# A change to a kernel

A Trainium2 kernel in raw Bass. Each change is traced through the code before it is run; then its result is given, and at the end why.

## The inputs

From the reference program:

~~~python
D_MODEL = 1024
BATCH = 1
SEQ = 1024
DEPTH = 2
DEC_BATCH = 8
DEC_SEQ = 8
PAST_LEN = 8192
PAGE_SIZE = 128
GLA_HEADS = 4
GLA_DK = 32
GLA_DV = 64
GLA_WIDTH = GLA_HEADS * GLA_DV
GLA_LOWRANK = 16
GLA_GATE_TAU = 16.0
GLA_CHUNK = 32
LRU_WIDTH = 256
LRU_BLOCKS = 4
LRU_BLOCK_W = LRU_WIDTH // LRU_BLOCKS
CONV_WIDTH = 4
LRU_C = 8.0
MLA_HEADS = 8
MLA_NOPE = 64
MLA_ROPE = 32
MLA_V = 64
MLA_WIDTH = MLA_HEADS * MLA_V
MLA_Q_LORA = 256
MLA_KV_LORA = 128
ROPE_THETA = 10000.0
ATTN_Q_BLOCK = 128
MIX_WIDTH = GLA_WIDTH + LRU_WIDTH + MLA_WIDTH
D_FF = -(-8 * D_MODEL // (3 * 256)) * 256
DEEPNORM_ALPHA = (2.0 * DEPTH) ** 0.25
DEEPNORM_BETA = (8.0 * DEPTH) ** -0.25
IN_SIZES = (GLA_HEADS * GLA_DK, GLA_HEADS * GLA_DK, GLA_WIDTH, GLA_WIDTH, GLA_LOWRANK,
            LRU_WIDTH, LRU_WIDTH, MLA_Q_LORA, MLA_KV_LORA, MLA_ROPE)
IN_COLS = sum(IN_SIZES)
kernel_name = 'hybrid_gla_rglru_mla_deepnorm_adaln_step'
~~~

The reference program's inputs, by name, type and shape:

~~~text
x_prompt: float32 [1, 1024, 1024]
x_sample: float32 [8, 8, 1024]
c_prompt: float32 [1, 1024]
c_sample: float32 [8, 1024]
state_gla: float32 [2, 8, 4, 32, 64]
state_lru: float32 [2, 8, 256]
state_conv: float32 [2, 8, 3, 256]
cache_ckv: float32 [2, 640, 128, 128]
cache_krope: float32 [2, 640, 128, 32]
page_table: int32 [8, 64]
ln_in_g: float32 [1024]
ln_in_b: float32 [1024]
w_ada: float32 [2, 1024, 6144]
b_ada: float32 [2, 6144]
w_in: float32 [2, 1024, 1712]
gla_w_gate: float32 [2, 16, 128]
gla_b_gate: float32 [2, 128]
gla_norm_g: float32 [2, 64]
lru_conv_w: float32 [2, 4, 256]
lru_conv_b: float32 [2, 256]
lru_w_a: float32 [2, 4, 64, 64]
lru_b_a: float32 [2, 256]
lru_w_x: float32 [2, 4, 64, 64]
lru_b_x: float32 [2, 256]
lru_lambda: float32 [2, 256]
mla_q_norm_g: float32 [2, 256]
mla_w_uq: float32 [2, 256, 8, 96]
mla_kv_norm_g: float32 [2, 128]
mla_w_uk: float32 [2, 128, 8, 64]
mla_w_uv: float32 [2, 128, 8, 64]
w_out: float32 [2, 1024, 1024]
ln1_g: float32 [2, 1024]
ln1_b: float32 [2, 1024]
ffn_w_gu: float32 [2, 1024, 5632]
ffn_w_down: float32 [2, 2816, 1024]
ln2_g: float32 [2, 1024]
ln2_b: float32 [2, 1024]
~~~

## The kernel

This version passes the check below. Parts that the changes do not touch are left out, as marked.

~~~python
from contextlib import ExitStack
import numpy as np
import concourse.bass as bass
from concourse import mybir
F32 = mybir.dt.float32
BF16 = mybir.dt.bfloat16
F32R = mybir.dt.float32r
I32 = mybir.dt.int32
ALU = mybir.AluOpType
ACT = mybir.ActivationFunctionType
AX = mybir.AxisListType
P = 128
# ... lines 13 to 18 stand in the diff
T = TP + TS
NBLK = 9
SMP = NBLK - 1
GROUPS = [(0, 384), (384, 384), (768, 320)]
PAST, PAGE = 8192, 128
H_GLA, DK, DV = 4, 32, 64
LOWRANK = 16
TAU = 16.0
GC = 32
# ... lines 28 to 41 left out
CA = 512
CB = LOWRANK + QL + L + ROPE
B_DQ, B_KV, B_KR = LOWRANK, LOWRANK + QL, LOWRANK + QL + L
Q_ADA, Q_LN1G, Q_LN1B, Q_LN2G, Q_LN2B = 0, 48, 56, 64, 72
# ... lines 46 to 52 stand in the diff
    return P if blk < SMP else TS
def constants(n_phys):
    c = np.zeros((P, C_N), np.float32)
# ... lines 56 to 59 left out
        same = t[:, None] // ch == t[None, :] // ch
# ... lines 61 to 79 left out
    for b in range(NBLK):
        n = rows(b)
        c[:n, C_RT + b * 32:C_RT + b * 32 + HALF] = cos[b * P:b * P + n]
        c[:n, C_RT + b * 32 + HALF:C_RT + b * 32 + 32] = sin[b * P:b * P + n]
    c[64:96, C_RC:C_RC + T] = np.concatenate([cos.T, cos.T])
# ... lines 85 to 90 stand in the diff
def build(nc, a, out, n_phys):
    ctx = ExitStack()
    with ctx:
        base0 = -(-nc.sbuf_base // 64) * 64
        def at(name, off, shape, dt=F32):
            return nc.alloc_sbuf_tensor_at(name, shape, dt, offset=base0 + off)[:]
        o_xt, o_ht, o_c = 0, KD * T * 4, 2 * KD * T * 4
        XT = at("xT", o_xt, [P, KD, T])
        HT = at("hT", o_ht, [P, KD, T])
        CST = at("consts", o_c, [P, C_N])
# ... lines 101 to 104 left out
        CTT = at("cT", o, [P, KD, 9]); o += up(KD * 36)
        ADA = at("adaT", o, [P, 48, 9]); o += up(48 * 36)
        PRM = at("params", o, [P, Q_N]); o += up(Q_N * 4)
# ... lines 108 to 115 left out
        TMPF = at("ffn_sample_tmp", o, [P, 2, TS]); o += up(2 * TS * 4)
# ... lines 117 to 126 left out
        TOKA = at("gv_gg", o, [P, NBLK, CA]); o += up(NBLK * CA * 4)
# ... lines 128 to 130 left out
        end = nc.sbuf_usable_end - base0
# ... lines 132 to 136 left out
        PSUM = ctx.enter_context(nc.psum_tensor("psum", [P, 8, 512], F32))
        def bank(i, n=1):
            return PSUM[:, i:i + n, :].rearrange("p b x -> p (b x)")
# ... lines 140 to 143 left out
        def sem(name):
            s = held[-1].enter_context(nc.semaphore(name))
            taken.append(s.num)
            return s
# ... lines 148 to 171 left out
        def bc(ap, n):
            return ap.unsqueeze(len(ap.shape)).to_broadcast(list(ap.shape) + [n])
# ... lines 174 to 212 left out
        def ln_back(g_col, b_col, src, name, modulate=None):
# ... lines 214 to 240 left out
                def _(act):
                    ln_rows(None, None, act, src, tr, st, sq, nm, None)
                    act.wait_ge(xd, 1)
                    back(act, 0, lambda o, i, s, b: act.activation(o, i, ACT.Identity, bias=b, scale=s))
                    if modulate is not None:
                        act.wait_ge(ed, len(gg) // 2)
                        act.wait_ge(ea, len(gg) // 2)
                        for c in range(0, KD, 2):
                            modulate_prompt(act, c, *modulate)
# ... lines 250 to 279 left out
        def residual(eng, lk, done, tmp, ps, c, n, gate):
            t0, w = GROUPS[n]
            wp = min(t0 + w, TP) - t0
            ins = eng.scalar_tensor_tensor(XT[:, c, t0:t0 + wp], ps[:, 0:wp], ADA[:, gate + c, 0:1],
                                           XT[:, c, t0:t0 + wp], ALU.mult, ALU.add)
            if wp < w:
                tmp = tmp[:, c % 2, :]
                lk(eng.tensor_tensor(tmp.rearrange("p (b t) -> p b t", b=SB),
                                     ps[:, wp:w].rearrange("p (b t) -> p b t", b=SB),
                                     bc(ADA[:, gate + c, 1:9], ST), ALU.mult))
                ins = eng.tensor_tensor(XT[:, c, TP:T], XT[:, c, TP:T], tmp, ALU.add)
            ins.then_inc(done, 1)
        def three_passes(pe, o, wh, wl, xh, xl, first, last):
            wh, wl, xh, xl = (v.bitcast(F32R) for v in (wh, wl, xh, xl))
# ... lines 294 to 346 stand in the diff
            items = [("T", m, n) for m in range(6) for n in range(3)]
            items += [("A", b, 0) for b in range(NBLK)] + [("B", b, 0) for b in range(NBLK)]
            s_wi, s_p = [sem(f"w_in_{x}_in") for x in "012345AB"], sem("params_in")
            with nc.Block() as block:
                @block.sync
                def _(sp):
                    for m in range(6):
                        sp.dma_start(WT[:, :, m * P:m * P + P], of("w_in_T")[:, :, m * P:m * P + P]).then_inc(s_wi[m], 16)
                    sp.dma_start(WA, of("w_in_A")).then_inc(s_wi[6], 16)
# ... lines 356 to 361 stand in the diff
                        if kind == "T" and n == 0:
                            pe.wait_ge(s_wi[i], 16)
# ... lines 364 to 409 left out
                def _(act):
                    read(act, 0)
                @block.vector
                def _(dve):
                    read(dve, 1)
                @block.gpsimd
                def _(pool):
                    pool.memset(LXP[:, :, 0:3], 0.0)
        o = r2
        XC = at("xc", o, [P, 2, T]); o += up(2 * T * 4)
# ... lines 420 to 423 left out
        WLRU = at("w_lru", o, [P, 2, 2, P]); o += up(4 * P * 4)
# ... lines 425 to 431 left out
        def stage_lru():
            s_in, s_st, s_out = sem("lru_weights_in"), sem("conv_state_placed"), sem("lru_stored")
            s_xc, s_g, s_r, s_sp, s_l, s_e = (sem(x) for x in (
# ... lines 435 to 446 stand in the diff
                    sp.wait_ge(s_out, 32)
                @block.gpsimd
                def _(pool):
                    pool.wait_ge(s_in, 48)
# ... lines 451 to 459 left out
                    for c in range(2):
                        pool.wait_ge(s_r, 4 * (c + 1) + 2 * (c + 1))
# ... lines 462 to 478 stand in the diff
                    lk = chain(act, "lru_act")
                    lk(act.activation(SPL[:, 0, :], PRM[:, Q_LAM:Q_LAM + 2], ACT.Abs))
# ... lines 481 to 490 stand in the diff
                        act.wait_ge(s_l, c + 1)
                        act.activation(LA[:, c], LR[:, c], ACT.Exp, scale=-1.0).then_inc(s_e, 1)
                        act.wait_ge(s_e, 2 * c + 1)
                        act.activation(LR[:, c], LR[:, c], ACT.Tanh).then_inc(s_e, 1)
                    for c in range(2):
                        act.wait_ge(s_f, c + 1)
                        act.activation(LF[:, c], LF[:, c], ACT.Sqrt).then_inc(s_sq, 1)
                    act.activation(LG[:, 0], LG[:, 0], ACT.Gelu_apprx_tanh).then_inc(s_ge, 1)
                    act.activation(LG[:, 1], LG[:, 1], ACT.Gelu_apprx_tanh).then_inc(s_ge, 1)
# ... lines 500 to 505 stand in the diff
                    lk(dve.tensor_scalar(SP8, SP8, LRU_C, None, ALU.mult))
# ... lines 507 to 551 left out
        GB = at("log_forget", o, [P, NBLK, P]); o += up(NBLK * P * 4)
        GX = at("gla_tmp", o, [P, NBLK, H_GLA * DV]); o += up(NBLK * 256 * 4)
        OG = at("gla_o", o, [P, NBLK, H_GLA * DV]); o += up(NBLK * 256 * 4)
        EX = at("gla_exps", o, [P, 5, P]); o += up(5 * P * 4)
        EG = at("gla_chunk_decay", o, [P, 2, 8]); o += up(64)
        QB = at("gla_q_blocks", o, [P, H_GLA, P]); o += up(512 * 4)
        KP = at("gla_k_prime", o, [P, P]); o += up(512)
        Q2 = at("gla_q_inter", o, [P, P]); o += up(512)
        K2 = at("gla_k_inter", o, [P, P]); o += up(512)
# ... lines 561 to 563 left out
        UM = at("gla_update", o, [P, 2, 256]); o += up(2048)
        Q2M = at("gla_q_by_seq", o, [P, SB, TS]); o += up(SB * TS * 4)
        K2M = at("gla_k_by_seq", o, [TS, SB, P]); o += up(SB * P * 4)
# ... lines 567 to 571 left out
        assert o <= end, (o, end)
        def stage_gla():
# ... lines 574 to 584 stand in the diff
                    sp.dma_start(WG, of("gla_w_gate")).then_inc(s_in, 16)
                    sp.dma_start(BG, of("gla_b_gate")).then_inc(s_in, 16)
                    sp.dma_start(GN, of("gla_norm_g").partition_broadcast(P)).then_inc(s_in, 16)
                    sp.wait_ge(s_z, 2)
# ... lines 589 to 594 stand in the diff
                        sp.dma_start(of("gla_prompt")[b, :], SR[b, 0, DV * h:DV * h + DV]).then_inc(s_out, 16)
                        sp.dma_start(of("gla_sample")[b], SS0[b, :, DV * h:DV * h + DV]).then_inc(s_out, 16)
                    sp.wait_ge(s_out, 2 * H_GLA * 16)
                @block.gpsimd
                def _(pool):
                    lk = chain(pool, "gla_pool")
                    pool.memset(QB, 0.0).then_inc(s_z, 1)
                    pool.wait_ge(s_z, 1)
                    pool.memset(SS0, 0.0).then_inc(s_z, 1)
                    pool.wait_ge(s_z, 2)
                    lk(pool.memset(SR[:, 0, :], 0.0))
                    lk(pool.memset(GB[TS:P, SMP, :], 0.0))
                    lk(pool.memset(TOKA[TS:P, SMP, :], 0.0))
                    pool.memset(OG[TS:P, SMP, :], 0.0).then_inc(s_z, 1)
# ... lines 609 to 611 left out
                def _(pe):
                    pe.wait_ge(s_in, 48)
                    for blk in range(NBLK):
                        n = rows(blk)
                        if blk >= 2:
                            pe.wait_ge(s_gc, blk - 1)
# ... lines 618 to 624 stand in the diff
                    for blk in range(NBLK):
                        n, nch = rows(blk), chunks(blk)
                        cg, cl = (C_GP, C_LP) if blk < SMP else (C_GS, C_LS)
                        t0 = blk * P
                        if blk:
                            pe.wait_ge(s_f, blk)
                        pe.matmul(bank(0)[:, 0:2 * n + nch], GB[0:n, blk, :], CST[0:n, cg:cg + 2 * n + nch],
# ... lines 632 to 648 stand in the diff
                        for h in range(H_GLA):
# ... lines 650 to 655 stand in the diff
                                b = slice(GC * c, GC * c + GC)
                                ins = pe.matmul(bank(3)[b, 256:512], Q2[:, b], SR[:, c, :], start=False,
                                                stop=True, skip_group_check=True)
                        else:
                            pe.wait_ge(s_k2, 1)
                            for c in range(nch):
                                ins = pe.matmul(bank(3)[0:n, 256:512], Q2M[:, c, :], SS0[:, c, :], start=False,
# ... lines 663 to 680 stand in the diff
                    lk = chain(act, "gla_act")
                    for blk in range(NBLK):
                        n = rows(blk)
                        act.wait_ge(s_gt, blk + 1)
                        act.copy(GLT[:, blk % 2, 0:n], bank(blk % 2)[0:LOWRANK, 0:n]).then_inc(s_gc, 1)
                    act.wait_ge(s_gp, NBLK)
# ... lines 687 to 693 stand in the diff
                    act.activation(GX[:, :, 0:P], GX[:, :, 0:P], ACT.Ln, bias=1.0).then_inc(s_a, 1)
                    for blk in range(NBLK):
                        n, nch = rows(blk), chunks(blk)
                        if blk:
                            act.wait_ge(s_f, blk)
                        if blk >= 2:
                            act.wait_ge(s_s, blk - 1)
                        act.wait_ge(s_cum, blk + 1)
                        act.activation(EX[:, 2, 0:n], bank(0)[:, n:2 * n], ACT.Exp)
                        act.activation(EG[:, blk % 2, 0:nch], bank(0)[:, 2 * n:2 * n + nch], ACT.Exp)
                        act.activation(EX[0:n, 3, :], bank(1)[0:n, 0:P], ACT.Exp).then_inc(s_e, 1)
# ... lines 705 to 710 stand in the diff
                    for c in range(2):
# ... lines 712 to 718 stand in the diff
                    dve.wait_ge(s_a, 1)
# ... lines 720 to 726 stand in the diff
                    dve.wait_ge(s_in, 48)
                    dve.wait_ge(s_si, 64)
                    dve.wait_ge(s_z, 3)
                    for blk in range(NBLK):
                        n, nch = rows(blk), chunks(blk)
# ... lines 732 to 745 left out
                        if blk == SMP:
                            dve.tensor_tensor(Q2M, Q2[:, 0:n].unsqueeze(1).to_broadcast([P, SB, TS]),
                                              CST[:, C_CS:C_CS + 512].rearrange("p (b t) -> p b t", b=SB), ALU.mult)
                            for b in range(SB):
# ... lines 750 to 756 stand in the diff
                                          ALU.mult).then_inc(s_am, 1)
                        if blk < SMP:
                            dve.wait_ge(s_u, blk + 1)
                            if blk:
# ... lines 761 to 767 stand in the diff
                                                               ALU.mult, ALU.add)
                                if c < nch - 1:
                                    lk(ins)
                            ins.then_inc(s_s, 1)
                            dve.wait_ge(s_s, blk + 1)
                        dve.wait_ge(s_o, blk + 1)
                        lk(dve.tensor_copy(OG[0:n, blk, :], bank(3)[0:n, 0:256]))
                        dve.tensor_tensor(OG[0:n, blk, :], OG[0:n, blk, :], bank(3)[0:n, 256:512],
                                          ALU.add).then_inc(s_oc, 1)
                        if blk == SMP:
# ... lines 778 to 784 stand in the diff
                    dve.wait_ge(s_oc, NBLK)
                    lk(dve.tensor_tensor(GX, OG, OG, ALU.mult))
                    dve.tensor_reduce(GS, GX.rearrange("p b (h v) -> p (b h) v", h=H_GLA), AX.X,
                                      ALU.add).then_inc(s_n, 1)
                    dve.wait_ge(s_sg, 1)
                    lk(dve.reciprocal(GS, GS))
                    o4 = OG.rearrange("p b (h v) -> p (b h) v", h=H_GLA)
                    lk(dve.tensor_tensor(o4, o4, bc(GS, DV), ALU.mult))
# ... lines 793 to 798 stand in the diff
        CKS = at("ckv_sample", o, [TS, P]); o += up(512)
# ... lines 800 to 1394 left out
                def _(sp):
                    sp.dma_start(WO, of("w_out")).then_inc(s_w, 16)
                @block.tensor
                def _(pe):
                    pe.wait_ge(s_w, 16)
                    for g, (c, n) in enumerate(gg):
                        t0, w = GROUPS[n]
                        if g >= 8:
                            pe.wait_ge(s_ev, g - 7)
                        for k in range(KD):
                            ins = pe.matmul(bank(g % 8)[:, 0:w], WO[:, k, c * P:c * P + P], HT[:, k, t0:t0 + w],
                                            start=(k == 0), stop=(k == KD - 1))
                        ins.then_inc(s_mm, 1)
                @block.vector
                def _(dve):
                    lk = chain(dve, "out_dve")
                    for g, (c, n) in enumerate(gg):
                        dve.wait_ge(s_mm, g + 1)
                        residual(dve, lk, s_ev, TMPR, bank(g % 8), c, n, M_G1)
        PARTS = [(0, 6), (6, 12), (12, 17), (17, NF)]
        NKU = 6
        NSW = 3
        o = r1
        HH = at("h_hi", o, [P, KD, T]); o += up(KD * T * 4)
        HL = at("h_lo", o_ht, [P, KD, T])
        UH = at("ffn_act_hi", o, [P, NKU, T]); o += up(NKU * T * 4)
# ... lines 1421 to 1427 stand in the diff
            s_w = [sem(f"w_ffn_{i}_in") for i in range(NSW)]
# ... lines 1429 to 1435 stand in the diff
                    pieces += [("g", f, f0, KD), ("u", f, f0, KD)]
                pieces += [("d", c, f0, f1 - f0) for c in range(KD)]
# ... lines 1438 to 1440 left out
            seen, number = {"g": 0, "u": 0, "d": 0}, []
# ... lines 1442 to 1445 left out
            with nc.Block() as block:
                @block.sync
                def _(sp):
                    for i, (kind, c, f0, nk) in enumerate(pieces):
                        if i >= NSW:
                            sp.wait_ge(s_mm, 3 * (i - NSW + 1))
                        if kind == "d":
                            src = a["w_down"][bass.ds(layer[0], 1), c, :, f0:f0 + nk]
                        else:
# ... lines 1455 to 1474 stand in the diff
                        for k in range(nk):
                            if g == 0:
# ... lines 1477 to 1493 stand in the diff
                    for g, (i, n) in enumerate(gg):
# ... lines 1495 to 1498 left out
                def _(act):
                    def split(i):
                        nk = pieces[i][3]
                        act.wait_ge(s_w[i % NSW], 16 * (i // NSW + 1))
                        act.copy(WHI[:, i % NSW, 0:nk].bitcast(F32R), WRAW[:, i % NSW, 0:nk]).then_inc(s_wh, 1)
                    def group(g, i, n):
                        kind, f, f0, _ = pieces[i]
                        t0, w = GROUPS[n]
                        if kind == "g":
# ... lines 1508 to 1514 stand in the diff
                                     UT[:, f - f0, t0:t0 + w]).then_inc(s_uh, 1)
                    for k in range(KD):
                        act.copy(HH[:, k].bitcast(F32R), HT[:, k]).then_inc(s_hh, 1)
                    order(split, group)
                @block.vector
                def _(dve):
# ... lines 1521 to 1532 left out
                    def group(g, i, n):
                        kind, c, f0, _ = pieces[i]
                        t0, w = GROUPS[n]
# ... lines 1536 to 1542 stand in the diff
                            if n == 2:
                                rest(c, f0, 2)
                        elif kind == "d":
                            dve.wait_ge(s_mm, g + 1)
# ... lines 1547 to 1560 stand in the diff
        with nc.Block() as block:
            @block.sync
            def _(sp):
                sp.dma_start(CST, a["consts"]).then_inc(s_c, 16)
                sp.dma_start(CROW, a["c_rows"]).then_inc(s_c, 16)
                sp.dma_start(IBASE, a["idx_base"]).then_inc(s_c, 16)
                sp.dma_start(PT, a["page_of"]).then_inc(s_c, 16)
                sp.dma_start(Z[:, 0:SMP, :], a["x_prompt"].rearrange("(b p) d -> p b d", p=P)).then_inc(s_c, 16)
                sp.dma_start(Z[0:TS, SMP, :], a["x_sample"]).then_inc(s_c, 16)
                sp.dma_start(PRM[:, Q_LN1G:Q_LN1G + 16], a["ln_in"]).then_inc(s_c, 16)
                sp.wait_ge(s_c, 7 * 16)
            @block.scalar
            def _(act):
                act.wait_ge(s_c, 7 * 16)
                act.activation(SROW, CROW, ACT.Silu).then_inc(s_cv, 1)
            @block.tensor
            def _(pe):
                pe.wait_ge(s_cv, 1)
                for c in range(KD):
                    ins = pe.transpose(bank(0)[:, c * 9:c * 9 + 9], SROW[:, c * P:c * P + P],
                                       CST[0:9, C_ID:C_ID + 9])
                ins.then_inc(s_cv, 1)
# ... lines 1583 to 1612 left out
            def _(pe):
                for blk in range(NBLK):
                    n = rows(blk)
                    if blk >= 4:
                        pe.wait_ge(s_yc, blk - 3)
                    for c in range(KD):
                        ins = pe.transpose(bank(2 * (blk % 4), 2)[0:n, c * P:c * P + P],
                                           XT[:, c, blk * P:blk * P + n], ident)
                    ins.then_inc(s_y, 1)
            @block.scalar
            def _(act):
                for blk in range(NBLK):
                    n = rows(blk)
                    act.wait_ge(s_y, blk + 1)
                    act.mul(Z[0:n, blk, :], bank(2 * (blk % 4), 2)[0:n, :], 1.0 / ALPHA).then_inc(s_yc, 1)
            @block.sync
            def _(sp):
                for blk in range(NBLK):
                    n = rows(blk)
                    sp.wait_ge(s_yc, blk + 1)
                    dst = out["y_prompt"][blk * P:blk * P + P, :] if blk < SMP else out["y_sample"]
                    sp.dma_start(dst, Z[0:n, blk, :]).then_inc(s_yo, 16)
                sp.wait_ge(s_yo, NBLK * 16)
# ... lines 1636 to 1649 left out
    params = np.concatenate(
        [np.roll(chunked(x["b_ada"], 48), -1, 0)] + [chunked(x[k], KD) for k in ("ln1_g", "ln1_b", "ln2_g", "ln2_b")]
        + [conv_w] + [chunked(x[k], 2) for k in ("lru_conv_b", "lru_b_a", "lru_b_x", "lru_lambda")], -1)
# ... lines 1653 to 1720 left out
~~~

## The check

Each version is built for the chip and then run in the instruction-level simulator with its race detector on. The run must end, and the outputs must be finite and agree with the reference within bounds. A version can fail by a data race, a semaphore race, a deadlock, NaN or inf, wrong values, a read of memory that it has not written, or a refusal by the build. The simulator fills memory that was never written with NaN and refuses most reads of bytes that still belong to an earlier tile.

## Change 1, to the kernel above

~~~diff
--- before.py
+++ after.py
@@ -13,6 +13,7 @@
 D = 1024
 KD = D // P
 DEPTH = 2
+assert DEPTH == 2
 TP = 1024
 SB, ST = 8, 8
 TS = SB * ST
@@ -46,7 +47,7 @@
 Q_CW, Q_CB, Q_BA, Q_BX, Q_LAM, Q_N = 80, 88, 90, 92, 94, 96
 M_SH1, M_SC1, M_G1, M_SH2, M_SC2, M_G2 = 0, 8, 16, 24, 32, 40
 C_ID, C_GP, C_LP, C_MP, C_GS, C_LS, C_MS, C_BD = 0, 128, 388, 516, 644, 780, 844, 908
-C_CM, C_ONE, C_SM, C_RT, C_RC, C_CS, C_RM, C_N = 1164, 1292, 1420, 1932, 2220, 3308, 3820, 3828
+C_CM, C_ONE, C_SM, C_RT, C_RC, C_CS, C_RM, C_SEL, C_N = 1164, 1292, 1420, 1932, 2220, 3308, 3820, 3828, 3837
 def up(n):
     return -(-n // 32) * 32
 def rows(blk):
@@ -85,6 +86,7 @@
     c[96:128, C_RC:C_RC + T] = np.concatenate([-sin.T, sin.T])
     c[:, C_CS:C_CS + 512] = (np.arange(512)[None, :] // TS == np.arange(512)[None, :] % TS // ST)
     c[:TS, C_RM:C_RM + SB] = ks[:, None] // ST == np.arange(SB)[None, :]
+    c[:, C_SEL:C_SEL + 9] = i[:, None] % 32 == np.arange(9)[None, :]
     half = (i % 2)[:, None]
     base = np.concatenate([half * NCH + np.arange(NCH)[None, :], half], 1).astype(np.float32)
     return c, base
@@ -294,53 +296,92 @@
             pe.matmul(o, wh, xh, start=first, stop=False)
             pe.matmul(o, wh, xl, start=False, stop=False)
             return pe.matmul(o, wl, xh, start=False, stop=last)
-        def ada_vectors(eng, done, ps):
-            eng.tensor_tensor(ADA, ps[:, 0:48 * 9].rearrange("p (m n) -> p m n", n=9),
-                              bc(PRM[:, Q_ADA:Q_ADA + 48], 9), ALU.add).then_inc(done, 1)
+        def ada_vectors(eng, done, ps, n_m):
+            eng.tensor_tensor(ADA[:, 0:n_m], ps[:, 0:n_m * 9].rearrange("p (m n) -> p m n", n=9),
+                              bc(PRM[:, Q_ADA:Q_ADA + n_m], 9), ALU.add).then_inc(done, 1)
             eng.wait_ge(done, 1)
-            for m in (M_SC1, M_SC2):
+            for m in (M_SC1, M_SC2)[0:1 if n_m <= M_SC2 else 2]:
                 eng.tensor_scalar(ADA[:, m:m + 8, :], ADA[:, m:m + 8, :], 1.0, 1.0 / ALPHA, ALU.add,
                                   ALU.mult).then_inc(done, 1)
-        def of(name):
+        def of(name, at=None):
             v = a[name] if name in a else out[name]
             names = "abcdefg"[:len(v.shape) - 1]
-            return v[bass.ds(layer[0], 1)].rearrange(f"o {' '.join(names)} -> (o {names[0]}) {' '.join(names[1:])}")
+            return v[bass.ds(layer[0] if at is None else at, 1)].rearrange(f"o {' '.join(names)} -> (o {names[0]}) {' '.join(names[1:])}")
         layer = [None]
-        NAR = 4
+        NA1 = 4
         o = r1 + up(NBLK * D * 4)
-        WADA = at("w_ada_ring", o, [P, NAR, 4, KD, P])
-        assert o + NAR * 4 * KD * P * 4 <= end
+        WADA = at("w_ada_first", o, [P, NA1, 4, KD, P]); o += NA1 * 4 * KD * P * 4
+        AV1 = at("ada_rows_first", o, [P, NA1, 512]); o += NA1 * 512 * 4
+        assert o <= end
+        def ada_quarter(pe, acc, src, k):
+            j = k % 4
+            return pe.matmul(acc[32 * j:32 * j + 9], CTT[:, k, :], src, start=(k < 4), stop=(k >= 4))
         def stage_ada():
-            s_w = [sem(f"w_ada_{i}_in") for i in range(NAR)]
-            s_p, s_done, s_add = sem("ada_params_in"), sem("ada_piece_done"), sem("ada_ready")
+            s_w = [sem(f"w_ada_{i}_in") for i in range(NA1)]
+            s_p, s_z, s_acc, s_row = sem("ada_params_in"), sem("ada_banks_zero"), sem("ada_rows_in_psum"), sem("ada_rows_kept")
+            s_done, s_add = sem("ada_turned"), sem("ada_ready")
             def load(eng, par):
-                for j in range(par, 12, 2):
-                    if j >= NAR:
-                        eng.wait_ge(s_done, j - NAR + 1)
-                    eng.dma_start(WADA[:, j % NAR], a["w_ada"][DEPTH - 1, 4 * j:4 * j + 4].rearrange(
-                        "m p k n -> p m k n")).then_inc(s_w[j % NAR], 16)
+                for j in range(par, NA1, 2):
+                    eng.dma_start(WADA[:, j], a["w_ada"][DEPTH - 1, 4 * j:4 * j + 4].rearrange(
+                        "m p k n -> p m k n")).then_inc(s_w[j], 16)
             with nc.Block() as block:
                 @block.sync
                 def _(sp):
+                    load(sp, 0)
                     sp.dma_start(PRM[:, Q_ADA:Q_ADA + 48], a["params"][DEPTH - 1, :, Q_ADA:Q_ADA + 48]).then_inc(s_p, 16)
-                    load(sp, 0)
                 @block.scalar
                 def _(act):
                     load(act, 1)
+                    for j in range(NA1):
+                        act.wait_ge(s_acc, j + 1)
+                        act.copy(AV1[:, j], bank(j)).then_inc(s_row, 1)
                 @block.tensor
                 def _(pe):
-                    for j in range(12):
-                        pe.wait_ge(s_w[j % NAR], 16 * (j // NAR + 1))
+                    pe.wait_ge(s_z, 1)
+                    for j in range(NA1):
+                        pe.wait_ge(s_w[j], 16)
+                        for k in range(KD):
+                            ins = ada_quarter(pe, bank(j).rearrange("p (m n) -> p m n", m=4), WADA[:, j, :, k, :], k)
+                        ins.then_inc(s_acc, 1)
+                    for j in range(NA1):
+                        pe.wait_ge(s_row, j + 1)
                         for m in range(4 * j, 4 * j + 4):
-                            for k in range(KD):
-                                ins = pe.matmul(bank(0)[:, m * 9:m * 9 + 9], WADA[:, j % NAR, m % 4, k, :],
-                                                CTT[:, k, :], start=(k == 0), stop=(k == KD - 1))
-                        ins.then_inc(s_done, 1)
+                            ins = pe.matmul(bank(4)[:, m * 9:m * 9 + 9], AV1[:, j, (m % 4) * P:(m % 4) * P + P],
+                                            CST[:, C_SEL:C_SEL + 9], start=True, stop=True)
+                    ins.then_inc(s_done, 1)
                 @block.vector
                 def _(dve):
+                    dve.memset(bank(0, NA1), 0.0).then_inc(s_z, 1)
                     dve.wait_ge(s_p, 16)
-                    dve.wait_ge(s_done, 12)
-                    ada_vectors(dve, s_add, bank(0))
+                    dve.wait_ge(s_done, 1)
+                    ada_vectors(dve, s_add, bank(4), 4 * NA1)
+        WAN = at("w_ada_pair", o_ht + 4 * T * 4, [P, 2, 2, KD, P])
+        AEV = at("ada_rows", (end - 1024) // 32 * 32, [P, 256])
+        ADA_LRU, ADA_PAIRS = 6, 24
+        def ada_row(m):
+            return None if m < M_G1 else DEPTH - 1 - layer[0]
+        def ada_load(eng, pairs, s_aw, s_aa):
+            for q, p in enumerate(pairs):
+                if q >= 2:
+                    eng.wait_ge(s_aa, q - 1)
+                eng.dma_start(WAN[:, q % 2], of("w_ada", ada_row(2 * p))[2 * p:2 * p + 2].rearrange(
+                    "m p k n -> p m k n")).then_inc(s_aw[q % 2], 16)
+        def ada_turn(pe, p):
+            for m in (2 * p, 2 * p + 1):
+                ins = pe.matmul(bank(7)[:, m * 9:m * 9 + 9], AEV[:, (m % 2) * P:(m % 2) * P + P],
+                                CST[:, C_SEL:C_SEL + 9], start=True, stop=True)
+            return ins
+        def ada_pair(pe, pairs, q, s_aw, s_ac, s_aa):
+            if q:
+                pe.wait_ge(s_ac, q)
+                ada_turn(pe, pairs[q - 1])
+            pe.wait_ge(s_aw[q % 2], 16 * (q // 2 + 1))
+            for k in range(KD):
+                ins = ada_quarter(pe, bank(6)[:, 0:256].rearrange("p (m n) -> p m n", m=2), WAN[:, q % 2, :, k, :], k)
+            ins.then_inc(s_aa, 1)
+        def ada_keep(act, q, s_aa, s_ac):
+            act.wait_ge(s_aa, q + 1)
+            act.copy(AEV, bank(6)[:, 0:256]).then_inc(s_ac, 1)
         def stage_in():
             s_mm = sem("in_group_done")
             s_ev = (sem("in_read_act"), sem("in_read_dve"))
@@ -356,6 +397,9 @@
                     sp.dma_start(WB, of("w_in_B")).then_inc(s_wi[7], 16)
                     sp.dma_start(PRM, of("params")).then_inc(s_p, 16)
                     sp.wait_ge(s_p, 16)
+                    sp.dma_start(PRM[:, Q_ADA + M_G1:Q_ADA + 48],
+                                 of("params", ada_row(M_G1))[:, Q_ADA + M_G1:Q_ADA + 48]).then_inc(s_p, 16)
+                    sp.wait_ge(s_p, 32)
                 @block.tensor
                 def _(pe):
                     for g, (kind, i, n) in enumerate(items):
@@ -435,12 +479,16 @@
                 "xc_ready", "lru_gate_in_psum", "lru_sigmoid_done", "softplus_done", "decay_log", "decay_exp"))
             s_f, s_sq, s_ix, s_h, s_ge, s_hn = (sem(x) for x in (
                 "lru_factor", "lru_root", "lru_ix", "lru_h", "lru_gelu", "lru_last"))
+            s_aw = [sem("w_ada_pair_0_in"), sem("w_ada_pair_1_in")]
+            s_az, s_aa, s_ac, s_at = sem("ada_bank_zero"), sem("ada_rows_in_psum"), sem("ada_rows_kept"), sem("ada_turned")
+            pairs = range(0, ADA_LRU)
             with nc.Block() as block:
                 @block.sync
                 def _(sp):
                     sp.dma_start(WLRU, of("w_lru")).then_inc(s_in, 16)
                     sp.dma_start(CVS, of("conv_state")).then_inc(s_in, 16)
                     sp.dma_start(H0, of("lru_state")).then_inc(s_in, 16)
+                    ada_load(sp, pairs, s_aw, s_aa)
                     sp.wait_ge(s_hn, 2)
                     sp.dma_start(of("conv_out"), CVO).then_inc(s_out, 16)
                     sp.dma_start(of("lru_out"), HN).then_inc(s_out, 16)
@@ -462,17 +510,22 @@
                         pool.tensor_tensor(LI[:, c], LI[:, c], XC[:, c], ALU.mult).then_inc(s_ix, 1)
                 @block.tensor
                 def _(pe):
-                    pe.wait_ge(s_in, 48)
+                    pe.wait_ge(s_az, 1)
                     g = 0
                     for c in range(2):
+                        for q in range(c * ADA_LRU // 2, (c + 1) * ADA_LRU // 2):
+                            ada_pair(pe, pairs, q, s_aw, s_ac, s_aa)
+                        pe.wait_ge(s_in, 48)
                         pe.wait_ge(s_xc, c + 1)
                         for w in range(2):
                             for t0, n in GROUPS:
-                                if g >= 8:
-                                    pe.wait_ge(s_r, g - 7)
-                                pe.matmul(bank(g % 8)[:, 0:n], WLRU[:, w, c, :], XC[:, c, t0:t0 + n],
+                                if g >= 6:
+                                    pe.wait_ge(s_r, g - 5)
+                                pe.matmul(bank(g % 6)[:, 0:n], WLRU[:, w, c, :], XC[:, c, t0:t0 + n],
                                           start=True, stop=True).then_inc(s_g, 1)
                                 g += 1
+                    pe.wait_ge(s_ac, ADA_LRU)
+                    ada_turn(pe, pairs[-1]).then_inc(s_at, 1)
                 @block.scalar
                 def _(act):
                     g = 0
@@ -481,10 +534,12 @@
                     lk(act.activation(SPL[:, 0, :], SPL[:, 0, :], ACT.Exp, scale=-1.0))
                     act.activation(SPL[:, 1, :], SPL[:, 0, :], ACT.Ln, bias=1.0).then_inc(s_sp, 1)
                     for c in range(2):
+                        for q in range(c * ADA_LRU // 2, (c + 1) * ADA_LRU // 2):
+                            ada_keep(act, q, s_aa, s_ac)
                         for dst, b in ((LR, Q_BA), (LI, Q_BX)):
                             for t0, n in GROUPS:
                                 act.wait_ge(s_g, g + 1)
-                                act.activation(dst[:, c, t0:t0 + n], bank(g % 8)[:, 0:n], ACT.Sigmoid,
+                                act.activation(dst[:, c, t0:t0 + n], bank(g % 6)[:, 0:n], ACT.Sigmoid,
                                                bias=PRM[:, b + c:b + c + 1]).then_inc(s_r, 1)
                                 g += 1
                     for c in range(2):
@@ -500,6 +555,7 @@
                 @block.vector
                 def _(dve):
                     lk = chain(dve, "lru_dve")
+                    dve.memset(bank(6), 0.0).then_inc(s_az, 1)
                     dve.wait_ge(s_sp, 1)
                     lk(dve.tensor_scalar(SP8, PRM[:, Q_LAM:Q_LAM + 2], -1.0, 0.0, ALU.mult, ALU.max))
                     lk(dve.tensor_tensor(SP8, SP8, SPL[:, 1, :], ALU.add))
@@ -574,11 +630,16 @@
             s_in, s_si, s_out, s_z = sem("gla_in"), sem("gla_states_in"), sem("gla_stored"), sem("gla_zeroed")
             s_gt, s_gc, s_gp, s_a, s_ab = (sem(x) for x in (
                 "glrT_in_psum", "glrT_copied", "gate_in_psum", "gate_abs_ln", "log_forget_ready"))
-            s_cum, s_cl, s_e, s_f, s_at, s_am, s_o, s_u, s_s = (sem(x) for x in (
+            s_cum, s_cl, s_e, s_f, s_at_, s_am, s_o, s_u, s_s = (sem(x) for x in (
                 "cumulated", "clamped", "gla_exp", "gla_factors", "attn_in_psum", "attn_masked",
                 "gla_o_in_psum", "update_in_psum", "state_ready"))
             s_oc, s_k2, s_n, s_sg, s_og, s_t, s_tc = (sem(x) for x in (
                 "gla_o_copied", "sample_factors", "gla_rms_sum", "gla_silu", "gla_gated", "gla_turned", "gla_turn_read"))
+            s_aw = [sem("w_ada_pair_0_in"), sem("w_ada_pair_1_in")]
+            s_aa, s_ac, s_at, s_av = sem("ada_rows_in_psum"), sem("ada_rows_kept"), sem("ada_turned"), sem("ada_ready")
+            s_uh = sem("update_half_in_psum")
+            pairs = range(ADA_LRU, ADA_PAIRS)
+            UB = (4, 5, 2)
             with nc.Block() as block:
                 @block.sync
                 def _(sp):
@@ -589,6 +650,7 @@
                     for h in range(H_GLA):
                         sp.dma_start(SS0[DK * h:DK * h + DK, :, DV * h:DV * h + DV],
                                      of("gla_state")[DK * h:DK * h + DK]).then_inc(s_si, 16)
+                    ada_load(sp, pairs, s_aw, s_aa)
                     sp.wait_ge(s_s, SMP + SB)
                     for h in range(H_GLA):
                         b = slice(DK * h, DK * h + DK)
@@ -618,7 +680,7 @@
                         pe.transpose(bank(blk % 2)[0:LOWRANK, 0:n], TOKB[0:n, blk, 0:LOWRANK],
                                      CST[0:n, C_ID:C_ID + n]).then_inc(s_gt, 1)
                         pe.wait_ge(s_gc, blk + 1)
-                        o_ = bank(4 + blk // 4)[0:n, (blk % 4) * P:(blk % 4) * P + P]
+                        o_ = bank(2 + blk // 4)[0:n, (blk % 4) * P:(blk % 4) * P + P]
                         pe.matmul(o_, GLT[:, blk % 2, 0:n], WG, start=True, stop=False)
                         pe.matmul(o_, CST[0:1, C_ONE:C_ONE + n], BG, start=False, stop=True).then_inc(s_gp, 1)
                     pe.wait_ge(s_ab, 1)
@@ -632,17 +694,23 @@
                                   start=True, stop=True)
                         pe.matmul(bank(1)[0:n, 0:P], CST[0:n, cl:cl + n], GB[0:n, blk, :], start=True, stop=True)
                         pe.transpose(bank(1)[0:n, P:2 * P], GKT[:, t0:t0 + n], ident).then_inc(s_cum, 1)
+                        ada_pair(pe, pairs, 2 * blk, s_aw, s_ac, s_aa)
                         pe.wait_ge(s_f, blk + 1)
-                        pe.matmul(bank(2)[0:n, 0:H_GLA * n].rearrange("s (h t) -> s h t", h=H_GLA), KP[:, 0:n],
-                                  QB[:, :, 0:n], start=True, stop=True).then_inc(s_at, 1)
                         if blk:
                             pe.wait_ge(s_s, blk)
+                        def update(c):
+                            b = slice(GC * c, GC * c + GC)
+                            return pe.matmul(bank(4 + c % 2)[:, 256 * (c // 2):256 * (c // 2) + 256], K2[b, :],
+                                             TOKA[b, blk, 0:256], start=True, stop=True)
                         if blk < SMP:
-                            for c in range(nch):
-                                b = slice(GC * c, GC * c + GC)
-                                ins = pe.matmul(bank(4 + c)[:, 0:256], K2[b, :], TOKA[b, blk, 0:256],
-                                                start=True, stop=True)
-                            ins.then_inc(s_u, 1)
+                            update(0)
+                            update(1).then_inc(s_uh, 1)
+                        pe.matmul(bank(2)[0:n, 0:H_GLA * n].rearrange("s (h t) -> s h t", h=H_GLA), KP[:, 0:n],
+                                  QB[:, :, 0:n], start=True, stop=True).then_inc(s_at_, 1)
+                        if blk < SMP:
+                            pe.wait_ge(s_uh, blk + 1)
+                            update(2)
+                            update(3).then_inc(s_u, 1)
                         pe.wait_ge(s_am, blk + 1)
                         if blk:
                             pe.wait_ge(s_oc, blk)
@@ -650,6 +718,7 @@
                             pe.matmul(bank(3)[0:n, DV * h:DV * h + DV], AM[0:n, h, 0:n],
                                       TOKA[0:n, blk, DV * h:DV * h + DV], start=(h == 0), stop=True,
                                       skip_group_check=True)
+                        ada_pair(pe, pairs, 2 * blk + 1, s_aw, s_ac, s_aa)
                         if blk < SMP:
                             pe.wait_ge(s_s, blk + 1)
                             for c in range(nch):
@@ -663,18 +732,20 @@
                                                 stop=(c == nch - 1), skip_group_check=True)
                         ins.then_inc(s_o, 1)
                     for c in range(SB):
-                        if c >= 4:
-                            pe.wait_ge(s_s, SMP + 1 + c - 4)
-                        pe.matmul(bank(4 + c % 4)[:, 0:256], K2M[:, c, :], TOKA[0:TS, SMP, 0:256],
+                        if c >= 3:
+                            pe.wait_ge(s_s, SMP + 1 + c - 3)
+                        pe.matmul(bank(UB[c % 3])[:, 0:256], K2M[:, c, :], TOKA[0:TS, SMP, 0:256],
                                   start=True, stop=True).then_inc(s_u, 1)
+                    pe.wait_ge(s_ac, len(pairs))
+                    ada_turn(pe, pairs[-1]).then_inc(s_at, 1)
                     pe.wait_ge(s_og, 1)
                     for c in range(2):
                         for blk in range(NBLK):
                             g = c * NBLK + blk
                             n = rows(blk)
-                            if g >= 8:
-                                pe.wait_ge(s_tc, g - 7)
-                            pe.transpose(bank(g % 8)[:, 0:n], OG[0:n, blk, c * P:c * P + P],
+                            if g >= 6:
+                                pe.wait_ge(s_tc, g - 5)
+                            pe.transpose(bank(g % 6)[:, 0:n], OG[0:n, blk, c * P:c * P + P],
                                          CST[0:n, C_ID:C_ID + n]).then_inc(s_t, 1)
                 @block.scalar
                 def _(act):
@@ -687,7 +758,7 @@
                     act.wait_ge(s_z, 3)
                     for blk in range(NBLK):
                         n = rows(blk)
-                        act.activation(GX[0:n, blk, 0:P], bank(4 + blk // 4)[0:n, (blk % 4) * P:(blk % 4) * P + P],
+                        act.activation(GX[0:n, blk, 0:P], bank(2 + blk // 4)[0:n, (blk % 4) * P:(blk % 4) * P + P],
                                        ACT.Abs)
                     lk(act.copy(GX[TS:P, SMP, 0:P], GB[TS:P, SMP, :]))
                     lk(act.activation(GX[:, :, 0:P], GX[:, :, 0:P], ACT.Exp, scale=-1.0))
@@ -705,6 +776,8 @@
                         act.wait_ge(s_cl, blk + 1)
                         act.activation(EX[:, 1, 0:n], EX[:, 0, 0:n], ACT.Exp, scale=-1.0)
                         act.activation(EX[:, 4, 0:n], EX[:, 0, 0:n], ACT.Exp).then_inc(s_e, 1)
+                        ada_keep(act, 2 * blk, s_aa, s_ac)
+                        ada_keep(act, 2 * blk + 1, s_aa, s_ac)
                     act.wait_ge(s_n, 1)
                     act.activation(GS, GS, ACT.Sqrt, scale=1.0 / DV, bias=EPS[:, 1:2]).then_inc(s_sg, 1)
                     act.activation(TOKA[:, :, 256:512], TOKA[:, :, 256:512], ACT.Silu).then_inc(s_sg, 1)
@@ -712,7 +785,7 @@
                         for blk in range(NBLK):
                             g, n = c * NBLK + blk, rows(blk)
                             act.wait_ge(s_t, g + 1)
-                            act.copy(HT[:, c, blk * P:blk * P + n], bank(g % 8)[:, 0:n]).then_inc(s_tc, 1)
+                            act.copy(HT[:, c, blk * P:blk * P + n], bank(g % 6)[:, 0:n]).then_inc(s_tc, 1)
                 @block.vector
                 def _(dve):
                     lk = chain(dve, "gla_dve")
@@ -720,7 +793,7 @@
                     for blk in range(NBLK):
                         n = rows(blk)
                         ins = dve.scalar_tensor_tensor(
-                            GB[0:n, blk, :], bank(4 + blk // 4)[0:n, (blk % 4) * P:(blk % 4) * P + P], 0.0,
+                            GB[0:n, blk, :], bank(2 + blk // 4)[0:n, (blk % 4) * P:(blk % 4) * P + P], 0.0,
                             GX[0:n, blk, 0:P], ALU.min, ALU.subtract)
                     ins.then_inc(s_ab, 1)
                     dve.wait_ge(s_ab, 1)
@@ -750,7 +823,7 @@
                                 ins = dve.tensor_scalar(K2M[:, b, :], K2[0:TS, :],
                                                         CST[0:TS, C_RM + b:C_RM + b + 1], None, ALU.mult)
                             ins.then_inc(s_k2, 1)
-                        dve.wait_ge(s_at, blk + 1)
+                        dve.wait_ge(s_at_, blk + 1)
                         dve.tensor_tensor(AM[0:n, :, 0:n],
                                           bank(2)[0:n, 0:H_GLA * n].rearrange("s (h t) -> s h t", h=H_GLA),
                                           CST[0:n, cm:cm + n].unsqueeze(1).to_broadcast([n, H_GLA, n]),
@@ -761,7 +834,7 @@
                                 dve.wait_ge(s_o, blk)
                                 lk(dve.tensor_copy(SR[:, 0, :], SR[:, 4, :]))
                             for c in range(nch):
-                                lk(dve.tensor_tensor(UM[:, c % 2, :], bank(4 + c)[:, 0:256],
+                                lk(dve.tensor_tensor(UM[:, c % 2, :], bank(4 + c % 2)[:, 256 * (c // 2):256 * (c // 2) + 256],
                                                      CST[:, C_BD:C_BD + 256], ALU.mult))
                                 ins = dve.scalar_tensor_tensor(SR[:, c + 1, :], SR[:, c, :],
                                                                EG[:, blk % 2, c:c + 1], UM[:, c % 2, :],
@@ -778,7 +851,7 @@
                             lk(dve.tensor_copy(SR[:, 0, :], SR[:, 4, :]))
                             for c in range(nch):
                                 dve.wait_ge(s_u, SMP + c + 1)
-                                lk(dve.tensor_tensor(UM[:, c % 2, :], bank(4 + c % 4)[:, 0:256],
+                                lk(dve.tensor_tensor(UM[:, c % 2, :], bank(UB[c % 3])[:, 0:256],
                                                      CST[:, C_BD:C_BD + 256], ALU.mult))
                                 dve.scalar_tensor_tensor(SS0[:, c, :], SS0[:, c, :], EG[:, blk % 2, c:c + 1],
                                                          UM[:, c % 2, :], ALU.mult, ALU.add).then_inc(s_s, 1)
@@ -793,6 +866,8 @@
                     lk(dve.tensor_tensor(o4, o4, GN.unsqueeze(1).to_broadcast([P, NBLK * H_GLA, DV]), ALU.mult))
                     dve.wait_ge(s_sg, 2)
                     dve.tensor_tensor(OG, OG, TOKA[:, :, 256:512], ALU.mult).then_inc(s_og, 1)
+                    dve.wait_ge(s_at, 1)
+                    ada_vectors(dve, s_av, bank(7), 48)
         o = r1
         QLAT = at("q_latT", o, [P, SB, H, ST]); o += up(TS * H * 4)
         QRB = at("q_rope_blocks", o, [P, SB, 4, H, ST]); o += up(SB * 4 * 64 * 4)
@@ -1421,7 +1496,6 @@
         UT, UL = at("ffn_act", o, [P, NKU, T]), at("ffn_act_lo", o, [P, NKU, T]); o += up(NKU * T * 4)
         WRAW, WLO = at("w_ffn", o, [P, NSW, KD, P]), at("w_ffn_lo", o, [P, NSW, KD, P]); o += up(NSW * KD * P * 4)
         WHI = at("w_ffn_hi", o, [P, NSW, KD, P]); o += up(NSW * KD * P * 4)
-        WAN = at("w_ada_next", o, [P, KD, P]); o += up(KD * P * 4)
         assert o <= end, (o, end)
         SGT = at("silu_tmp", o_small, [P, 3, 384])
         def stage_ffn():
@@ -1429,7 +1503,6 @@
             s_wh, s_wl, s_hh, s_hl = (sem(x) for x in ("w_ffn_rounded", "w_ffn_split", "h_rounded", "h_split"))
             s_mm, s_sl, s_um, s_uh, s_ul, s_dv = (sem(x) for x in (
                 "ffn_group_in_psum", "silu_done", "u_product", "u_rounded", "u_split", "down_added"))
-            s_aw, s_ad, s_ab = sem("w_ada_next_in"), sem("ada_next_piece_done"), sem("ada_next_biased")
             pieces = []
             for f0, f1 in PARTS:
                 for f in range(f0, f1):
@@ -1455,20 +1528,13 @@
                             src = a["w_gu"][bass.ds(layer[0], 1), 2 * c + (kind == "u")]
                         sp.dma_start(WRAW[:, i % NSW, 0:nk], src.rearrange("o p k n -> (o p) k n")).then_inc(
                             s_w[i % NSW], 16)
-                @block.gpsimd
-                def _(pool):
-                    for m in range(48):
-                        if m:
-                            pool.wait_ge(s_ad, m)
-                        pool.dma_start(WAN, a["w_ada"][bass.ds(layer[0], 1), m].rearrange(
-                            "o p k n -> (o p) k n")).then_inc(s_aw, 16)
                 @block.tensor
                 def _(pe):
                     for g, (i, n) in enumerate(gg):
                         kind, c, f0, nk = pieces[i]
                         t0, w = GROUPS[n]
-                        if g >= 7:
-                            pe.wait_ge(*number[g - 7])
+                        if g >= 8:
+                            pe.wait_ge(*number[g - 8])
                         if n == 0:
                             pe.wait_ge(s_wl, i + 1)
                         xh, xl = (UH, UL) if kind == "d" else (HH, HL)
@@ -1477,17 +1543,9 @@
                                 pe.wait_ge(s_hl, k + 1)
                             if kind == "d" and c == 0:
                                 pe.wait_ge(s_ul, 3 * (f0 + k) + n + 1)
-                            ins = three_passes(pe, bank(g % 7)[:, 0:w], WHI[:, i % NSW, k, :], WLO[:, i % NSW, k, :],
+                            ins = three_passes(pe, bank(g % 8)[:, 0:w], WHI[:, i % NSW, k, :], WLO[:, i % NSW, k, :],
                                                xh[:, k, t0:t0 + w], xl[:, k, t0:t0 + w], k == 0, k == nk - 1)
                         ins.then_inc(s_mm, 1)
-                        if n == 2:
-                            m = i - 4
-                            if 0 <= m < 48:
-                                pe.wait_ge(s_aw, 16 * (m + 1))
-                                for k in range(KD):
-                                    ins = pe.matmul(bank(7)[:, m * 9:m * 9 + 9], WAN[:, k, :], CTT[:, k, :],
-                                                    start=(k == 0), stop=(k == KD - 1))
-                                ins.then_inc(s_ad, 1)
                 def order(split, group):
                     split(0)
                     split(1)
@@ -1508,7 +1566,7 @@
                             act.wait_ge(s_mm, g + 1)
                             if f:
                                 act.wait_ge(s_um, 3 * (f - 1) + n + 1)
-                            act.activation(SGT[:, n, 0:w], bank(g % 7)[:, 0:w], ACT.Silu).then_inc(s_sl, 1)
+                            act.activation(SGT[:, n, 0:w], bank(g % 8)[:, 0:w], ACT.Silu).then_inc(s_sl, 1)
                         elif kind == "u":
                             act.wait_ge(s_um, 3 * f + n + 1)
                             act.copy(UH[:, f - f0, t0:t0 + w].bitcast(F32R),
@@ -1536,7 +1594,7 @@
                         if kind == "u":
                             dve.wait_ge(s_mm, g + 1)
                             dve.wait_ge(s_sl, 3 * c + n + 1)
-                            dve.tensor_tensor(UT[:, c - f0, t0:t0 + w], SGT[:, n, 0:w], bank(g % 7)[:, 0:w],
+                            dve.tensor_tensor(UT[:, c - f0, t0:t0 + w], SGT[:, n, 0:w], bank(g % 8)[:, 0:w],
                                               ALU.mult).then_inc(s_um, 1)
                             if n:
                                 rest(c, f0, n - 1)
@@ -1547,14 +1605,11 @@
                             before = number[g][1] - 1 - 24
                             if before >= 0:
                                 dve.wait_ge(s_dv, before + 1)
-                            residual(dve, lk, s_dv, TMPF, bank(g % 7), c, n, M_G2)
+                            residual(dve, lk, s_dv, TMPF, bank(g % 8), c, n, M_G2)
                     for k in range(KD):
                         dve.wait_ge(s_hh, k + 1)
                         dve.tensor_tensor(HL[:, k].bitcast(F32R), HT[:, k], HH[:, k], ALU.subtract).then_inc(s_hl, 1)
                     order(split, group)
-                    dve.wait_ge(s_ad, 48)
-                    dve.wait_ge(s_dv, number[-1][1])
-                    ada_vectors(dve, s_ab, bank(7))
         s_c, s_cv, s_prep = sem("consts_in"), sem("c_vectors"), sem("prepared")
         CROW = at("c_rows", r2, [9, D])
         SROW = at("silu_rows", r2 + D * 4, [9, D])
~~~

### Trace

1. Hunks in order.
- An assert; `C_SEL` = 3828, `C_N` = 3837 and the selector fill.
- `ada_vectors` gains `n_m`; `of` gains `at`.
- `stage_ada`: `WADA`, `AV1`, banks 0-4, six semaphore groups.
- New `WAN` inside `HT`'s bytes, `AEV`, and helpers on banks 6 and 7.
- `stage_in`: a second DMA into `PRM`, `s_p` to 32.
- `stage_lru`: pairs 0-5, gates on `g % 6`, memset of bank 6.
- `stage_gla`: pairs 6-23, gates in banks 2-4, updates in banks 4 and 5, `s_uh`, `UB`, transposes on `g % 6`, `ada_vectors` on bank 7.
- `stage_ffn`: ada work removed, `g % 8`.

2. `ada_quarter`. The output is `acc[32*j:32*j+9]`, starting at partition 0, 32, 64 or 96, with N = 512 or 256. k = 0..3 carry `start=True`, one per quadrant; k = 4..7 add. The Trainium skill, "PSUM — Partial Sum Buffer", states that groups in different quadrants of a bank are independent, so each quadrant ends with two chunks summed. Rows 9-31 of each quadrant keep the zeros from `dve.memset(bank(0, NA1), 0.0)` or `dve.memset(bank(6), 0.0)`, which `pe.wait_ge(s_z, 1)` and `pe.wait_ge(s_az, 1)` order first. The selector `i % 32 == n` adds the four quadrants. Each turn is a single `start=True, stop=True` matmul on its own nine columns (at most 423:432), and a later start clears bits, not data.

3. `stage_ada`. Each `WADA[:, j]` has its own semaphore and one load. Copy j waits `s_acc >= j+1`, turn j waits `s_row >= j+1`, and DVE waits `s_done` and `s_p`. With `n_m` = 16 <= 32 only `M_SC1` (8:16) is scaled. Space: 65536 + 8192 = 73728 bytes against 65536 before; `r1` and `end` are not printed, so the total cannot be formed.

4. `AEV = at("ada_rows", (end - 1024) // 32 * 32, [P, 256])` takes the last KiB of SBUF. Whether an LRU or GLA tensor reaches it depends on totals that are left out. `WAN` spans 16384 bytes from `HT` chunk 4 at byte 17408 to 33792, below chunk 7's end at 34816. GLA writes only `HT[:, c]` with c = 0, 1. The readers of `HT` in `stage_in` lie in an earlier block; the attention writes are left out.

5. Row choice. `ada_row` gives `None` (the rolled row `layer[0]`, next layer) for m < 16, and `1 - layer[0]` otherwise. By `np.roll(..., -1, 0)`, row 1 holds layer 0 and row 0 holds layer 1, so gates and second modulation come from the current layer. The biases follow: the second DMA overwrites `PRM[:, 16:48]` after `sp.wait_ge(s_p, 16)`. `ADA[:, 0:16]` is overwritten at the end of GLA, after this layer's first modulation. The stage order is left out.

6. Pair pipeline in LRU. Load q waits `s_aa >= q-1`, the last read of slot q % 2 by pair q-2. Pair q waits `s_ac >= q` before it overwrites bank 6 and turns pair q-1. Does keep q overwrite `AEV` while turn q-1 reads it? Keep q waits `s_aa >= q+1`, raised by pair q's last matmul, issued after the turn; the Trainium skill, "TensorE: Matmul & The Clock Gate", states matmuls end in program order. Counts: ACT keeps 0-2, six sigmoids, keeps 3-5, six sigmoids. PE pair 3 needs `s_ac >= 3`, met. Gate g = 6 waits `s_r >= 1` for bank 0; g = 11 waits 6 for bank 5. No cycle forms.

7. GLA gate phase. Gates fill banks 2, 3 (blocks 0-7) and 4 (block 8); transposes use 0 and 1. ACT reads after `s_gp >= 9`, DVE after `s_a >= 1`, and PE waits `s_ab >= 1` before the block loop rewrites banks 2-4.

8. GLA pairs: 18, indices 2·blk and 2·blk+1, last 17. Pair 0 of this stage has no `s_ac` wait; bank 6 was last copied in the LRU block, and nothing printed touches banks 6 or 7 otherwise. Cycle test: pair 2·blk+1 needs keep 2·blk, which ACT issues after its exponentials of blk. Those need `s_cum`, `s_cl`, `s_f >= blk` and `s_s >= blk-1`, none behind pair 2·blk+1. Keep 2·blk+1 blocks ACT until PE passes `s_am` and `s_oc >= blk`, both from DVE without ACT's next block. Pair 2·blk+2 then finds `s_ac >= 2·blk+2`. SP's `ada_load` follows the state loads and precedes `s_s >= 16`.

9. `update(c)`. c = 0, 1 write columns 0:256 of banks 4, 5 from row tiles 0 and 32; c = 2, 3 write 256:512 from row tiles 64 and 96. Different row tiles of one tiling mode into one bank × quadrant need synchronising, and `pe.wait_ge(s_uh, blk + 1)` gives it: `update(1)` has completed, hence `update(0)`. Against DVE's reads of the previous block, `pe.wait_ge(s_s, blk)` stands first, and `s_s` is raised after the chained reads of all four chunks. For blk = 0, `s_ab` covers bank 4. DVE reads after `s_u >= blk+1`, raised by `update(3)`. The moved attention matmul now waits `s_s >= blk`, raised later in DVE's stream than the bank 2 read of blk-1, which PE had also seen through `s_am >= blk`.

10. Sample updates on `UB` = (4, 5, 2). c = 0, 1 follow `s_s >= 8`; c = 2 writes bank 2 after `s_am >= 9`, the end of the mask read. c = 3 waits `s_s >= 9`, raised by DVE's c = 0; c = 7 (bank 5) waits 13, raised by c = 4. DVE reads bank `UB[c % 3]` after `s_u >= 9+c`.

11. GLA tail. The last turn waits `s_ac >= 18`; DVE reads bank 7 after `s_at >= 1` while transposes use banks 0-5, with g = 6 waiting `s_tc >= 1`. Columns 0:108 of bank 7 come from the LRU block, 108:432 from this one. In the LRU block turns cover m = 0..11, the final one after `s_ac >= 6`.

12. `stage_ffn`. Removed with the ada block are waits on `s_ad`, `s_aw` and the final `s_dv`; they guarded only `WAN`, bank 7 and `ADA`. Group g waits on `number[g - 8]`, the reader of the same bank `g % 8`.

13. Weighing. No printed line shows a certain fault. The riskiest new accesses are two row tiles writing banks 4 and 5, closed by `pe.wait_ge(s_uh, blk + 1)`, and the reuse of `AEV`, closed by `act.wait_ge(s_aa, q + 1)`. Remaining risk lies in unprinted space totals, the aliasing of `AEV` and `WAN`, and bank 6 and 7 contents carried across blocks. The forecast is a pass.

Verdict before the run: it passes the check (chance of passing: 62 in 100).

### Result

The version passed the check. It also gave the right result on a Trainium2 chip.

## Why change 1 passed

A near version failed with a data race:

~~~text
PsumBankConflict: PSUM bank conflict (core 0): PE WRITE(psum) and the earlier PE WRITE(psum) both use PSUM bank 4, partitions 0-31, and nothing orders them: the earlier instruction is PE instruction #527 and engine PE is only synchronized with PE instructions through #518. PSUM collision: two Tensor Engine matmuls from different row tiles (stationary operands at SBUF partitions 0 and 64, tiling mode 32x128) write the same PSUM bank quadrant (partitions 0-127 and 0-127) without ordering. The PE array runs different row tiles of one tiling mode concurrently; on trn2 this is NRT error 1004 (PSUM_COLLISION) at 4 or more fp32 columns per matmul and silently wrong sums at 1-2 columns.
[cut]
~~~

From that version to this one:

~~~diff
--- before.py
+++ after.py
@@ -638,4 +638,5 @@
             s_aw = [sem("w_ada_pair_0_in"), sem("w_ada_pair_1_in")]
             s_aa, s_ac, s_at, s_av = sem("ada_rows_in_psum"), sem("ada_rows_kept"), sem("ada_turned"), sem("ada_ready")
+            s_uh = sem("update_half_in_psum")
             pairs = range(ADA_LRU, ADA_PAIRS)
             UB = (4, 5, 2)
@@ -704,8 +705,9 @@
                         if blk < SMP:
                             update(0)
-                            update(1)
+                            update(1).then_inc(s_uh, 1)
                         pe.matmul(bank(2)[0:n, 0:H_GLA * n].rearrange("s (h t) -> s h t", h=H_GLA), KP[:, 0:n],
                                   QB[:, :, 0:n], start=True, stop=True).then_inc(s_at_, 1)
                         if blk < SMP:
+                            pe.wait_ge(s_uh, blk + 1)
                             update(2)
                             update(3).then_inc(s_u, 1)
~~~

The change packs the four chunk updates of a GLA block into two banks: `update(c)` writes `bank(4 + c % 2)` at columns `256 * (c // 2)`, with `K2[b, :]` starting at partition `GC * c` = 0, 32, 64, 96. Before the change each chunk had its own `bank(4 + c)`, which kept the row tiles apart. Now chunks 0 and 2 share bank 4, chunks 1 and 3 share bank 5.

The Trainium skill, "PSUM — Partial Sum Buffer", states that different row tiles may not access one bank at the same time and that software must synchronise them; disjoint columns do not help. The message agrees: it names bank 4 and stationary operands at partitions 0 and 64 in 32x128 mode, which matches `update(0)` and `update(2)`. In the near version only queue order, `update(1)` and the bank 2 matmul lay between them.

`update(1).then_inc(s_uh, 1)` fires on completion, and `pe.wait_ge(s_uh, blk + 1)` holds `update(2)` and `update(3)` until then. It covers `update(0)` too, because the Trainium skill, "TensorE: Matmul & The Clock Gate", states that matmuls end in program order. The near version on the chip: not run.

The trace in hindsight. Step 9 decided it: it named row tiles 0/64 in bank 4 and 32/96 in bank 5 and closed them with `pe.wait_ge(s_uh, blk + 1)`, the line the near version lacks. Three side remarks are false, and none bears on the verdict. Step 1 counts six semaphore groups in `stage_ada`, but the code makes seven (`s_w`, `s_p`, `s_z`, `s_acc`, `s_row`, `s_done`, `s_add`). Step 3 says that `end` is not printed, but its line `end = nc.sbuf_usable_end - base0` is; only its value is missing. Step 8 says that nothing printed otherwise touches banks 6 or 7; that holds for the printed LRU and GLA lines, but the printed `w_out` and FFN matmuls use `bank(g % 8)` and the final transposes use `bank(2 * (blk % 4), 2)`. Steps 3, 4 and 5 rested on what is not printed (the definition of `r1`, the value of `end`, the attention writes to `HT`, the stage order), as did step 8 on what runs between the LRU and GLA blocks. The pass settles the space total, the aliasing of `AEV` and `WAN`, and bank 6 and 7 contents carried between blocks; the chip run gave the right result as well.

To carry over. When a change folds matmuls into fewer PSUM banks, list each matmul's operand start partition per bank: two different row tiles of one tiling mode writing one bank × quadrant need between them a PE wait that implies the earlier matmul's completion, or an explicit drain, even at disjoint columns.
